# A change to a kernel

A Trainium2 kernel in raw Bass. Each change is traced through the code before it is run; then its result is given, and at the end why.

## The inputs

From the reference program:

~~~python
D_MODEL = 1024
BATCH = 1
SEQ = 256
DEPTH = 1
HEAD_DIM = 64
NSA_HEADS = 8
NSA_KV_HEADS = 2
NSA_GROUP = NSA_HEADS // NSA_KV_HEADS
SB_HEADS = 8
CMP_BLOCK = 32
CMP_STRIDE = 16
CMP_HIDDEN = HEAD_DIM
SEL_BLOCK = 64
SEL_TOPK = 16
WINDOW = 512
NSA_QBLOCK = 64
SB_QBLOCK = 128
N_BUCKETS = 32
MAX_DISTANCE = 128
D_FF = 4 * D_MODEL
EPS = 1e-6
FORCED_BONUS = 1e4
NEG_BLOCK = -1e9
NEG_LOGIT = -1e30
Q_A_W = NSA_HEADS * HEAD_DIM
KV_A_W = NSA_KV_HEADS * HEAD_DIM
GATE_A_W = NSA_HEADS * 3
SB_W = SB_HEADS * HEAD_DIM
IN_SPLITS = (Q_A_W, KV_A_W, KV_A_W, KV_A_W, KV_A_W, KV_A_W, KV_A_W, GATE_A_W, SB_W, SB_W, SB_W, D_MODEL, D_MODEL)
IN_WIDTH = Q_A_W + 6 * KV_A_W + GATE_A_W + 3 * SB_W + 2 * D_MODEL
MEM_LEN = 256
CHUNK = 128
SG_GROUPS = 8
SG_GROUP_DIM = 64
SG_WIDTH = SG_GROUPS * SG_GROUP_DIM
MLA_HEADS = 8
MLA_NOPE = 64
MLA_ROPE = 32
MLA_V = 64
MLA_QK = MLA_NOPE + MLA_ROPE
MLA_Q_RANK = 384
MLA_KV_RANK = 256
MLA_WIDTH = MLA_HEADS * MLA_V
MEM_HEADS = 4
COL_U = 0
def setup_inputs(seed=0):
    out = dict(first_inputs(seed))
    for name, value in second_inputs(seed + 1).items():
        if name != "x":
            out[name + "_2"] = value
    return out
def setup_inputs(seed=0):
    import zlib
    import numpy as np
    out = dict(_drawn_inputs(seed))
    spreads = {}
    factors = {'rel_bias': 3.27,
     'norm1_g': 8.0,
     'norm2_g': 5.325,
     'cmp_k_w1': 3.374,
     'cmp_k_w2': 3.211,
     'q_norm_g': 8.0,
     'k_norm_g': 8.0,
     'ffn1_norm_2': 2.901,
     'mix_norm_2': 2.846,
     'b_gate_2': 21.573,
     'sg_ln_g_2': 39.058,
     'sg_ln_b_2': 64.0,
     'mla_cq_norm_2': 8.0,
     'mla_ckv_norm_2': 8.0,
     'mla_q_norm_2': 8.0,
     'mla_k_norm_2': 8.0,
     'mem_norm_2': 8.0,
     'mem_q_norm_2': 8.0,
     'mem_k_norm_2': 8.0,
     'ffn2_norm_2': 10.623,
     'sg_b_2': 6.536}
    for name, (base, spread) in spreads.items():
        noise = np.random.default_rng([zlib.crc32(name.encode()), seed]).standard_normal(out[name].shape)
        drawn = base * np.exp(spread * noise) if base else spread * noise
        out[name] = __import__('jax').numpy.asarray(drawn.astype(out[name].dtype))
    for name, factor in factors.items():
        out[name] = (out[name] * factor).astype(out[name].dtype)
    return out
~~~

## The kernel

This version passes the check below. Parts that the changes do not touch are left out, as marked.

~~~python
from contextlib import ExitStack
import numpy as np
import concourse.bass as bass
from concourse import mybir
F32 = mybir.dt.float32
F32R = mybir.dt.float32r
I32 = mybir.dt.int32
ACT = mybir.ActivationFunctionType
ALU = mybir.AluOpType
AX = mybir.AxisListType
P = 128
T = 256
TT = T // P
D = 1024
KD = D // P
HD = 64
DFF, DFF2 = 4096, 2816
KF, KF2 = DFF // P, DFF2 // P
NEG = -1e30
EPS = 1e-6
N_CMP = 15
# ... lines 22 to 29 stand in the diff
C_BEFORE = ((0, 1, 2), (3, 4), (5, 6), (7,))
SPATIAL_AT = {2: (0,), 3: (1,), 4: (2,), 5: (3,), 6: (4,), 7: (5,), 8: (6, 7)}
SQ = 3
RING = 6
HALVES = 4
ADA_RING = 3
# ... lines 36 to 58 left out
def stream_chunks():
# ... lines 60 to 75 left out
        stationary("w_in", span(c), full)
    for b in range(4):
        stationary("w_in", span(b * HD, HD) + span((4 + b) * HD, HD), full)
# ... lines 79 to 86 stand in the diff
            stationary("w_in", span(c + b * P), full)
    for m in range(KD):
        stationary("w_up_nsa", span(m * P), [span(b * HD, HD) + span((4 + b) * HD, HD) for b in range(4)])
# ... lines 90 to 116 left out
    for b in range(RAW_GATES):
        stationary("mla_w_ukv_2", span(2 * b * P, HD) + span((2 * b + 1) * P, HD), [span(0), span(P)])
        stationary("w_in_2", span(D_GATE + b * P), full)
    for k in range(2):
        for j in range(4):
            out.append(("mla_w_ukv_2", span(k * P), span(2 * j * P + HD, HD) + span((2 * j + 1) * P + HD, HD)))
# ... lines 123 to 153 left out
def shape_constants():
# ... lines 155 to 176 left out
    buckets = np.zeros((33, 512), np.float32)
    buckets[bucket, np.arange(512)] = dist >= 0
    buckets[32] = np.where(dist >= 0, 0, NEG)
    inv = (np.float32(10000.0) ** (-np.arange(16, dtype=np.float32) / np.float32(16))).astype(np.float32)
    pair = inv[i % 16]
# ... lines 182 to 228 left out
def attn_names():
# ... lines 230 to 245 left out
    for i in range(12):
# ... lines 247 to 249 left out
        out += ["sg{}{}".format(*divmod(n, TT)) for n in SPATIAL_AT.get(i, ())]
# ... lines 251 to 256 left out
def build(nc, stream, ada, x_t, mem_t, cols_d, mats_d, buckets_d, table_d, pos_d, cmp_w2_d,
          cmp_pos_d, sg_w_d, sg_b_d, sg_ln_d, out_t):
    n_slots = stream.shape[0]
    where = plan_psum(proj_names(), attn_names(), long_names())
    with ExitStack() as ctx:
        def sb(name, shape, dt=F32):
            return ctx.enter_context(nc.sbuf_tensor(name, shape, dt))
        def sem(name):
            return ctx.enter_context(nc.semaphore(name))
        psum = [ctx.enter_context(nc.psum_tensor(f"bank{b}", [P, 512], F32)) for b in range(8)]
        rounded_view = {}
        def sb_split(name, shape):
            first = -(-nc.sbuf_base // 32) * 32
            t = sb(name, shape)
            rounded_view[t.name] = nc.alloc_sbuf_tensor_at(name + "_rounded", shape, F32R, offset=first)
            return t
        def R(ap):
            return bass.AP(rounded_view[ap.tensor.name], ap.offset, ap.ap)
# ... lines 275 to 277 left out
        def flat(t):
            return t.rearrange("p a b -> p (a b)")
        def flat4(t):
# ... lines 281 to 291 stand in the diff
        half_column = sb("half_column", [P, 1])
        x = sb("x", [P, KD, T])
        u_both = sb_split("u", [P, 2 * KD, T])
        u, u_lo = u_both[:, 0::2, :], u_both[:, 1::2, :]
        body = sb_split("body", [P, 64, T])
# ... lines 297 to 308 left out
        cmp_sb = attn_a[0:CMP_ROWS, 0, :].rearrange("p (w c) -> p w c", w=2)
# ... lines 310 to 313 left out
        squares = sb("squares", [P, SQ, T])
        log_ms = sb("log_ms", [P, T])
        rinv = sb("rinv", [P, 2, T])
        row_rinv = sb("row_rinv", [P, T])
        part = sb("part", [P, 2, T])
        mem_k = sb("mem_k", [P, 4, T])
        mem_v = sb("mem_v", [P, TT, 512])
        qa = sb("qa", [P, 4, T])
        kcat = sb_split("kcat", [P, 2, 528])
        attn_b_lo2 = flat(kcat[:, :, :])[:, 0:1024].rearrange("p (b t) -> p b t", t=T)
        vcat = sb("vcat", [P, TT, 2, 2, P])
        cmp_tanh = sb("cmp_tanh", [P, 2, 16])
        cmp_turned = sb("cmp_turned", [P, 2, 16])
# ... lines 327 to 334 stand in the diff
        gate_t = sb("gate_t", [P, 8, 6])
        sbw = flat(wide[:, 16:28, :]).rearrange("p (a b c) -> p a b c", a=2, b=4)
        logit = flat(wide[:, 24:32, :]).rearrange("p (a b) -> p a b", a=2)
# ... lines 338 to 343 left out
        stats = sb("stats", [P, 2, 4, 6])
        turned = sb("turned", [P, 2, 2, 512])
        turned_c = turned[:, :, :, 384:512]
        kc_ext = turned[:, :, :, :].rearrange("p a b c -> p (a b c)")[:, 0:4 * (T + 32)].rearrange("p (w h t) -> p w h t", w=2, h=2)
        kc_windows = kc_ext.rearrange("p w h t -> p w (h t)")
        gate_raw = turned[0:24, 1, 1, 0:T]
        row_squares = turned[:, :, :, :].rearrange("p a b c -> p (a b c)").rearrange("p (k t) -> p k t", t=T)
        pos_i = sb("pos_i", [P, T], I32)
        rope_n = row_squares[:, 0:4, :]
# ... lines 353 to 358 stand in the diff
        spare += [flat(wide[:, 4 * i:4 * i + 4, :]) for i in range(6)]
        ada_early = dict(zip(ADA_BY_POOL_QUEUE + ADA_BY_SP_QUEUE + (ADA_LAST,), spare))
        c_spread = flat(mem_k[:, :, :]).rearrange("p (k c) -> p k c", c=P)
        sg_stat = sb("sg_stat", [P, TT, 12])
# ... lines 363 to 365 left out
        ada_full = [sem(f"ada_full{i}") for i in range(ADA_RING)]
# ... lines 367 to 370 left out
        loaded = {n: sem(f"loaded_{n}") for n in ("x", "x_end", "mem", "mem_end", "mem_back", "cols", "mats", "bias_in", "small", "pos", "sg", "bias")}
# ... lines 372 to 396 left out
        lines_cleared = sem("lines_cleared")
        hidden_raw, hidden_rounded, hidden_ready = sem("hidden_raw"), sem("hidden_rounded"), sem("hidden_ready")
        latent_ready, k_pe_ready = sem("latent_ready"), sem("k_pe_ready")
# ... lines 400 to 405 stand in the diff
        act_step, dve_step = sem("act_step"), sem("dve_step")
        def full(eng, name):
            b, k = where[name]
            eng.wait_ge(bank_full[b], k + 1)
        def evacuated(eng, name):
            b, k = where[name]
            eng.wait_ge(bank_free[b], k + 1)
        first_plain = [c[0] for c in stream_chunks()].index("cmp_k_w1") // SLOT
        split_slots = [n for n in range(n_slots) if not first_plain <= n < first_plain + 2 * CMP_CHUNKS // SLOT]
        nth_split = {n: q for q, n in enumerate(split_slots)}
        first_of_pool = nth_split[next(i for i, c in enumerate(stream_chunks()) if c[0] == "w_in" and c[2] == span(C_MB)) // SLOT]
# ... lines 417 to 420 left out
        def gathered_blocks(row):
            return KD - 3 if row in (ROW_1, ROW_3) else KD - 1
# ... lines 423 to 436 left out
        def bank(name):
            return psum[where[name][0]]
        def free(ins, name):
            ins.then_inc(bank_free[where[name][0]], 1)
        def mat(name):
            return mats[:, MAT[name], :]
        def col(name, i=0, rows=slice(0, P)):
# ... lines 444 to 454 left out
        LO, HI = slice(0, 64), slice(64, P)
# ... lines 456 to 459 left out
        def _(sp):
# ... lines 461 to 464 left out
            sp.dma_start(cols[:, :], cols_d).then_inc(loaded["cols"], 16)
            for half, name in ((slice(0, 4), "x"), (slice(4, 8), "x_end")):
                sp.dma_start(x[:, half, :], x_t[:, half, :]).then_inc(loaded[name], 16)
# ... lines 468 to 474 left out
            sp.dma_start(mats[:, 2:, :], mats_d[:, 2:, :]).then_inc(loaded["mats"], 16)
            for r in range(4, RING):
                load(r, r)
            sp.dma_start(buckets, buckets_d).then_inc(loaded["bias_in"], 16)
            sp.dma_start(table[:, :], table_d).then_inc(loaded["bias_in"], 16)
            sp.dma_start(cmp_w2, cmp_w2_d).then_inc(loaded["small"], 16)
            for e, rr in enumerate((LO, HI)):
                sp.dma_start(kc_ext.rearrange("p w h t -> p (w h) t")[rr, :, T - e:T - e + 32],
                             cmp_pos_d[rr, :].unsqueeze(1).to_broadcast([HD, 4, 32])).then_inc(loaded["small"], 16)
            sp.dma_start(pos_i[:, :], pos_d).then_inc(loaded["pos"], 16)
            full(sp, "ada0b")
            for half, name in ((slice(0, 4), "mem"), (slice(4, 8), "mem_end")):
                sp.dma_start(mem_n[:, half, :], mem_t[:, half, :]).then_inc(loaded[name], 16)
# ... lines 488 to 500 left out
        def _(pe):
            at = {"chunk": 0, "owed": 0, "squares": 0}
            def mm(out, lhs, rhs, start=False, stop=False):
                return nc.tensor.matmul(out, lhs, rhs, start=start, stop=stop, skip_group_check=True)
            def claim(name):
                b, k = where[name]
                if k:
                    pe.wait_ge(bank_free[b], k)
                return psum[b]
            def done(ins, name):
                ins.then_inc(bank_full[where[name][0]], 1)
                slot_at[name] = max(at["chunk"] - 1, 0) // SLOT
            def take_plain():
                c = at["chunk"]
                if c % SLOT == 0:
                    i = c // SLOT
                    pe.wait_ge(slot_full[i % RING], 16 * (i // RING + 1))
                at["chunk"] = c + 1
                c %= RING * SLOT
                return ring[:, c * P:(c + 1) * P]
# ... lines 521 to 529 left out
            def give_back(ins, chunk):
                n = chunk // SLOT - at["owed"]
                if n > 0:
                    ins.then_inc(slot_used, n)
                    at["owed"] += n
            def project(name, k, rhs, ready=None):
                ps = claim(name)
                hi, lo = rhs
                for i in range(k):
                    chunk = at["chunk"]
# ... lines 540 to 546 left out
            def project_wide(name, k, rhs, ready=None):
                ps = claim(name)
                hi, lo = rhs
                for i in range(k):
                    chunk = at["chunk"]
# ... lines 552 to 557 left out
            def project_first(name, rhs, rounded, ready, before, halfway=None):
                ps = claim(name)
                hi, lo = rhs
                chunk = at["chunk"]
# ... lines 562 to 575 left out
            def project_tokens(names, k, lhs, width, halfway=None, ready=None):
                ps = [claim(n) for n in names]
                hi, lo = lhs
                for i in range(k):
                    if halfway and i == k // 2:
                        halfway()
                    chunk = at["chunk"]
# ... lines 583 to 602 left out
            def sum_gathered(name, row):
                ps = claim(name)
                pe.wait_ge(row_gathered, row - ROW_1 + 1)
                n = gathered_blocks(row)
                mm(ps[:, 0:T], mat("ones"), row_squares[:, n - 1, :], True)
                for i in range(n, KD):
                    pe.wait_ge(row_squares_ready, row * KD + i + 1)
                    ins = mm(ps[:, 0:T], mat("ones"), row_squares[:, i, :], stop=i == KD - 1)
                done(ins, name)
            def sum_row(name, row, src):
                ps = claim(name)
                for i in range(KD):
                    pe.wait_ge(row_squares_ready, row * KD + i + 1)
                    ins = mm(ps[:, 0:T], mat("ones"), src[:, i, :], i == 0, i == KD - 1)
                done(ins, name)
# ... lines 618 to 621 left out
            def ada_part(j):
                pe.wait_ge(ada_used, ada_steps_through(j))
                name = f"ada{j}"
                done(ada_columns(claim(name), j, 0), name)
            u_parts, hidden_parts, mem_parts = (u, u_lo), (hidden, hidden_lo), (mem_hi, mem_lo)
            def shift_chunk(c):
# ... lines 628 to 630 left out
                ps = bank(name) if two else claim(name)
# ... lines 632 to 634 left out
                if two == 3:
                    done(ins, name)
            def scale_columns(half):
                pe.wait_ge(scale_summed, 8 * half + 8)
                name = f"ada1{'ab'[half]}"
                ps = claim(name)
                for i in range(4 * half, 4 * half + 4):
                    ins = mm(ps[:, i:i + 1], ada_acc[:, 1, i * P:(i + 1) * P], half_column[:, :], True, True)
                done(ins, name)
# ... lines 644 to 655 left out
            ps = claim("mem_ss")
            pe.wait_ge(mem_summed, 3)
            done(mm(ps[:, 0:T], mat("ones"), mem_squares[:, 0, :], True, True), "mem_ss")
            project("ga", KD, u_parts)
            pe.wait_ge(loaded["bias_in"], 32)
            done(mm(claim("bias")[0:8, 0:512], table[:, :], buckets[:, :], True, True), "bias")
            pe.wait_ge(loaded["small"], 48)
            for n in ("kc", "vc", "ks", "kw"):
                project(n, KD, u_parts)
            pe.wait_ge(loaded["mats"], 16)
# ... lines 666 to 670 left out
                project(f"kb{b}", KD, u_parts)
                if b == 0:
                    sum_squares("qa3", "halves")
# ... lines 674 to 692 stand in the diff
                    ps = claim(f"cmp_turn_{n}")
                    done(mm(ps[:, 0:2 * N_CMP], cmp_sb[:, w, :], mats[0:CMP_ROWS, MAT["spread"], 0:2 * N_CMP],
                            True, True), f"cmp_turn_{n}")
                evacuated(pe, "ga")
                ps = claim("ga_turn")
                for t in range(TT):
                    ins = mm(ps[:, t * 24:(t + 1) * 24], gate_raw[:, t * P:(t + 1) * P], mats[0:24, MAT["ident"], 0:24], t == 0, t == TT - 1)
                done(ins, "ga_turn")
            def cmp_out():
                evacuated(pe, "cmp_turn_k")
                ps = claim("cmp_out_k")
                done(mm(ps[:, 0:N_CMP], cmp_w2[:, 0, :], cmp_turned[:, 0, 0:N_CMP], True, True), "cmp_out_k")
                evacuated(pe, "cmp_turn_v")
                ps = claim("cmp_out_v")
                done(mm(ps[0:N_CMP, 0:P], cmp_turned[:, 1, 0:N_CMP], cmp_w2[:, 1, :], True, True), "cmp_out_v")
            def cmp_sum():
                evacuated(pe, "cmp_out_k")
                done(mm(claim("ss_cmp")[:, 0:N_CMP], mat("halves"), cmp_k[:, 1, 0:N_CMP], True, True), "ss_cmp")
            def sb_scores(h):
                evacuated(pe, f"kb{h // 2}")
                evacuated(pe, f"qb{h // 2}")
                ps = claim(f"sbz{h}")
                mm(ps[:, 0:T], pair_k[:, h, 0:P], pair_q[:, h // 2, :], True)
                done(mm(ps[:, T:T + P], pair_k[:, h, P:T], pair_q[:, h // 2, P:T], stop=True), f"sbz{h}")
            def sb_logits(h):
# ... lines 718 to 720 left out
                mm(ps[:, 0:T], mat("neg_suffix"), soft[:, 0:T])
                mm(ps[:, P:T], mat("neg_ones"), soft[:, T:T + P])
                mm(ps[:, T:T + P], mat("neg_suffix"), soft[:, T:T + P])
# ... lines 724 to 726 left out
                masks = R(mat("not_before")).unsqueeze(1).to_broadcast([P, 2, P])
                mm(diagonal, ident_rounded[:, :], masks, stop=True).then_inc(sb_logits_ready, 1)
            def pair_values(b, name, weights):
                ps = claim(name)
                for s, own in enumerate((LO, HI)):
                    mm(ps[own, 0:T], pair_v[:, 0, 2 * b + s, own], weights(s)[:, 0:T], True)
                for s, own in enumerate((LO, HI)):
                    ins = mm(ps[own, P:T], pair_v[:, 1, 2 * b + s, own], weights(s)[:, T:T + P], stop=True)
                done(ins, name)
            def sb_values(b):
                for s in range(2):
                    evacuated(pe, f"sbz{2 * b + s}")
                pair_values(b, f"sbo{b}", lambda s: sbw[:, s, 3, :])
            def nsa_scores(i):
                q0, q1, k = qa[:, i // 2, 0:P], qa[:, i // 2, P:T], kcat[:, i % 2, :]
                ps = claim(f"nsa{i}a")
                mm(ps[:, 0:T], q0, k[:, 0:T], True)
                done(mm(ps[:, T:2 * T], q1, k[:, 272:528], stop=True), f"nsa{i}a")
                ps = claim(f"nsa{i}b")
                mm(ps[:, 0:272], q1, k[:, 0:272], True)
                done(mm(ps[:, 272:288], q0, k[:, T:272], stop=True), f"nsa{i}b")
            def turn_block(ps, at_col, src):
                return nc.tensor.transpose(ps[:, at_col:at_col + P], src, mat("ident"))
# ... lines 750 to 808 left out
            for m in range(KD):
# ... lines 810 to 813 left out
                if m == 0:
                    pe.wait_ge(loaded["mem_back"], 32)
# ... lines 816 to 860 left out
            def sum_k_squares(b):
                for h in (2 * b, 2 * b + 1):
                    pe.wait_ge(k_squares_ready, h + 1)
                    done(mm(claim(f"ss_uk{h}")[:, 0:T], mat("ones"), k_squares[:, 2 * (h % 2) + b % 2, :], True, True),
# ... lines 865 to 875 left out
            def scores(i):
                if i < 8:
                    ps = claim(f"mla{i}")
                    mm(ps[:, 0:P], pair_q[:, i, 0:P], pair_k[:, i, 0:P], True)
                    done(mm(ps[:, P:384], pair_q[:, i, P:T], pair_k[:, i, :], stop=True), f"mla{i}")
                else:
                    h = i - 8
                    evacuated(pe, f"qm{h}")
                    evacuated(pe, f"mem_k{h}")
                    ps = claim(f"mem{h}")
                    mm(ps[:, 0:T], qa[:, h, 0:P], mem_k[:, h, :], True)
                    done(mm(ps[:, T:2 * T], qa[:, h, P:T], mem_k[:, h, :], stop=True), f"mem{h}")
            def turn(i):
                pe.wait_ge(weights_ready, 8 + i + 1)
                w = logit[:, 1 - i % 2, :]
                if i < 8:
                    ps = claim(f"mlat{i}")
                    for j in range(3):
                        ins = turn_block(ps, j * P, w[:, j * P:(j + 1) * P])
                    done(ins, f"mlat{i}")
                else:
                    ps = claim(f"memt{i - 8}")
# ... lines 898 to 901 left out
                    done(ins, f"memt{i - 8}")
            def latent_values(b):
                for s in range(2):
                    evacuated(pe, f"mlat{2 * b + s}")
                pair_values(b, f"mlao{b}", lambda s: turned[:, s, 0, :])
            def memory_values(h):
                w = turned[:, h % 2, 0, :]
                evacuated(pe, f"memt{h}")
                ps = claim(f"memo{h}")
                mm(ps[:, 0:T], mem_v[:, 0, h * P:(h + 1) * P], w[:, 0:T], True)
                done(mm(ps[:, 0:T], mem_v[:, 1, h * P:(h + 1) * P], w[:, T:2 * T], stop=True), f"memo{h}")
            for n in ("uv0", "uv1", "mem_v0", "mem_v1"):
                evacuated(pe, n)
            pe.wait_ge(normed, 16)
            scores(0)
            for b in range(2, 4):
                project(f"su{b}", KD, u_parts)
            def spatial(b, c):
# ... lines 920 to 926 stand in the diff
                    project(f"gate{2 * i + RAW_GATES + 1}", KD, u_parts)
                elif i == 10:
                    pe.wait_ge(sg_ready, 4)
                    for m in range(KD):
                        project(f"br_a{m}", 4, (attn_a, attn_a_lo2))
                else:
                    for m in range(KD):
# ... lines 934 to 939 left out
                        project(f"br_b{m}", 4, (attn_b, attn_b_lo2), (lambda i: evacuated(pe, f"mlao{i}")) if m == 0 else None)
# ... lines 941 to 945 left out
                        memory_values(i - 9)
                    turn(i)
# ... lines 948 to 953 stand in the diff
                first = T if m in (1, 3) else 0
                return bank(f"mix2_{m}")[:, first:first + T]
            def mix_step(m, k):
                chunk = at["chunk"]
                w_hi, w_lo = take()
                give_back(mm(mix_out(m), w_hi, R(merged[:, k, :]), k == 0 and m not in (1, 3)), chunk)
                mm(mix_out(m), w_hi, R(merged_lo2[:, k, :]))
                return mm(mix_out(m), w_lo, R(merged[:, k, :]), stop=k == KD - 1)
            for m in (0, 2, 4, 5):
                claim(f"mix2_{m}")
            for k in range(KD // 2):
                for m in C_BEFORE[k]:
                    project(f"br_c{m}", 4, (attn_c, attn_c_lo2), (lambda i: evacuated(pe, f"memo{i}")) if m == 0 else None)
# ... lines 967 to 969 left out
            for m in range(MIX_EARLY):
# ... lines 971 to 974 left out
                slot_at[f"mix2_{m}"] = (at["chunk"] - 1) // SLOT
# ... lines 976 to 981 left out
        def _(pool):
            def load_ada(n):
                if n < ADA_EARLY + ADA_RING:
                    full(pool, "ada0b")
                else:
                    pool.wait_ge(ada_used, n - ADA_EARLY - ADA_RING + 1)
                pool.dma_start(ada_ring[:, (n - ADA_EARLY) % ADA_RING, :], ada[n]).then_inc(ada_full[(n - ADA_EARLY) % ADA_RING], 16)
# ... lines 989 to 993 left out
            def split_slot(q):
                pool.wait_ge(slot_rounded, q + 1)
                w = slot_weights(split_slots[q])
                pool.tensor_tensor(R(w), w, R(slot_round(q)), ALU.subtract).then_inc(slot_split_by_pool, 1)
            for n in range(ADA_EARLY, ADA_EARLY + ADA_RING):
                load_ada(n)
            evacuated(pool, "bias")
            pool.memset(vcmp, 0.0).then_inc(zeros_ready, 1)
            pool.dma_start(bias_rows, bias_line).then_inc(bias_stored, 16)
# ... lines 1003 to 1007 left out
            pool.dma_start(bias, bass.AP(bias_rows.tensor, bias_rows.offset, [[1, P], [512, 8], [1, T]])
                           ).then_inc(loaded["bias"], 16)
            pool.memset(bias_cmp[:, :, 0, :], NEG).then_inc(bias_cmp_filled, 1)
            pool.wait_ge(bias_cmp_filled, 1)
            pool.wait_ge(loaded["bias"], 16)
            for t, seen in enumerate((P // CMP_STRIDE - 1, N_CMP)):
                pool.tensor_copy(bias_cmp[:, :, t, 0:seen], backwards(bias, (seen - 1) * CMP_STRIDE, seen, CMP_STRIDE)).then_inc(lines_ready, 1)
            for n in range(ADA_EARLY + ADA_RING, ADA_LATE + ADA_RING):
# ... lines 1016 to 1022 left out
            def gather_squares(row, last):
                for i in range(1, gathered_blocks(row)):
                    split_slots_until(f"{last}{i}")
                    pool.wait_ge(row_squares_ready, row * KD + i + 1)
                    ins = pool.tensor_tensor(row_squares[:, i, :], row_squares[:, i - 1, :], row_squares[:, i, :], ALU.add)
                    if i < gathered_blocks(row) - 1:
# ... lines 1029 to 1033 left out
            evacuated(pool, "sbz7")
            pool.wait_ge(mem_stored, 32)
            pool.dma_start(R(mem_hi), mem_parts_kept[0]).then_inc(loaded["mem_back"], 16)
            split_slots_until("mb5")
            pool.wait_ge(logits_ready, 8)
            pool.dma_start(R(mem_lo), mem_parts_kept[1]).then_inc(loaded["mem_back"], 16)
            gather_squares(ROW_1, "mix")
            split_slots_until("mem_v1")
            for n in range(ADA_LATE + ADA_RING, 48):
                load_ada(n)
            pool.wait_ge(ada_used, ada_steps_through(5))
            pool.dma_start(sg_w[:, :, :], sg_w_d).then_inc(loaded["sg"], 16)
# ... lines 1046 to 1053 stand in the diff
                gather_squares(row, last)
            split_slots_until("f2d7")
        @block.scalar
        def _(act):
# ... lines 1058 to 1060 left out
            def round_slot(q, n):
# ... lines 1062 to 1064 left out
                a(R(slot_round(q)), slot_weights(n), ACT.Copy).then_inc(slot_rounded, 1)
# ... lines 1066 to 1069 left out
            def taken(name):
                ahead(name)
                evacuated(act, name)
# ... lines 1073 to 1092 left out
            def row_inv(name, reach=HALVES):
                n_row[0] += 1
                output(name, reach)
                free(a(log_ms[:, :], bank(name)[:, 0:T], ACT.Ln, scale=1.0 / D, bias=col("eps")), name)
                evacuated(act, name)
                a(row_rinv[:, :], log_ms[:, :], ACT.Exp, scale=-0.5).then_inc(row_rinv_ready, 1)
                act.wait_ge(row_rinv_ready, n_row[0])
            def round_row(row, hi, lo):
                for i in range(KD):
                    act.wait_ge(u_normed, (row - (row > ROW_2)) * KD + i + 1)
                    a(R(hi[:, i, :]), lo[:, i, :], ACT.Copy).then_inc(u_rounded, 1)
            def shift_row(row, shift, meanwhile=None):
                for i in range(KD):
                    if meanwhile and i in (2, 6):
                        ahead(meanwhile, i // 6)
                    act.wait_ge(u_normed, (row - (row > ROW_2)) * KD + i + 1)
                    a(R(u[:, i, :]), u_lo[:, i, :], ACT.Identity,
                      bias=mod[:, shift * 8 + i:shift * 8 + i + 1]).then_inc(u_rounded, 1)
            def copy(dst, name, src=None, **kw):
                output(name)
                free(a(dst, bank(name)[:, 0:T] if src is None else src, ACT.Copy, **kw), name)
            def spread_heads(dst, name):
                output(name)
                src = bank(name)[:, :].rearrange("p (b s d) -> p b s d", s=2, d=HD)
                dst = dst.rearrange("p (b s) c -> p b s c", s=2)
                a(dst[:, :, 0, 0:HD], src[:, :, 0, :], ACT.Copy)
                free(a(dst[:, :, 1, HD:P], src[:, :, 1, :], ACT.Copy), name)
            nc.scalar.preload_act_table_set("exp_and_others")
            act.wait_ge(loaded["cols"], 16)
            a(c_act[:, 0, :], cols[:, AT["c"]:AT["c"] + 8], ACT.Tanh, scale=0.5).then_inc(c_tanh_ready, 1)
            nc.scalar.preload_act_table_set("natural_log_exp_and_others")
            act.wait_ge(loaded["x"], 16)
            row_square(merged, x, lambda i: act.wait_ge(loaded["x_end"], 16) if i == KD // 2 else None)
# ... lines 1126 to 1134 left out
            for t in range(TT):
                output(f"vsw{t}")
                src = bank(f"vsw{t}")[:, 0:256].rearrange("p (r s d) -> p r s d", r=2, d=HD)
                a(vcat[:, t, :, 0, 0:HD], src[:, :, 0, :], ACT.Copy)
                free(a(vcat[:, t, :, 1, HD:P], src[:, :, 1, :], ACT.Copy), f"vsw{t}")
            act.wait_ge(loaded["mem"], 16)
            row_square(mem_squares, mem_n, lambda i: act.wait_ge(loaded["mem_end"], 16) if i == KD // 2 else None)
# ... lines 1142 to 1146 left out
            for w, n in enumerate(("kc", "vc")):
                output(n)
                for h, own in enumerate((LO, HI)):
                    for e, rr in enumerate((LO, HI)):
                        ins = a(kc_ext[rr, w, h, 0:T - e], bank(n)[own, e:T], ACT.Copy)
# ... lines 1152 to 1154 left out
            inv_rms("ks", HD, None)
            for b in range(4):
                square(f"qa{b}")
                inv_rms(f"qa{b - 1}" if b else "kw", HD, (lambda: taken((None, "ks", "kw", "qa0")[b])) if b else None)
            inv_rms("qa3", HD, lambda: taken("qa1"))
            act.wait_ge(loaded["mats"], 16)
            a(ident_rounded[:, :], mat("ident"), ACT.Copy).then_inc(mask_rounded, 1)
            a(R(mat("not_before")), mat("not_before"), ACT.Copy).then_inc(mask_rounded, 1)
            for b in range(4):
                output(f"kb{b}")
                ps = bank(f"kb{b}")
                a(pair_k[LO, 2 * b, :], ps[LO, 0:T], ACT.Copy)
                free(a(pair_k[HI, 2 * b + 1, :], ps[HI, 0:T], ACT.Copy), f"kb{b}")
            for b in range(4):
# ... lines 1169 to 1175 stand in the diff
                step(a(w[:, 0, :], bank(f"sbz{h}")[:, 0:384], ACT.Abs))
                step(a(w[:, 0, :], w[:, 0, :], ACT.Exp, scale=-1.0))
                a(w[:, 1, :], w[:, 0, :], ACT.Ln, bias=1.0).then_inc(sb_log_ready, 1)
# ... lines 1179 to 1183 left out
            for h in range(8):
                copy(gates[:, h, :], f"ma{h}")
                if h == 0:
                    nc.scalar.preload_act_table_set("exp_and_others")
                    for w, n in enumerate("kv"):
                        output(f"cmp_turn_{n}")
                        for s, rr in enumerate((LO, HI)):
# ... lines 1191 to 1195 left out
                if h == 1:
                    output("cmp_out_k")
                    a(cmp_k[:, 0, 0:N_CMP], bank("cmp_out_k")[:, 0:N_CMP], ACT.Copy)
# ... lines 1199 to 1202 left out
                    a(vcmp[0:N_CMP, 0, 0:HD], ps[0:N_CMP, 0:HD], ACT.Copy)
                    free(a(vcmp[0:N_CMP, 1, HD:P], ps[0:N_CMP, HD:P], ACT.Copy), "cmp_out_v")
                if h == 2:
                    output("ss_cmp")
                    free(a(cmp_k[:, 2, 0:N_CMP], bank("ss_cmp")[:, 0:N_CMP], ACT.Ln, scale=1.0 / HD, bias=col("eps")), "ss_cmp")
# ... lines 1208 to 1218 left out
            def nsa_exp(i):
                w = logit[:, 1 - i % 2, :]
                at = [w[:, 0:128], w[:, 128:256], w[:, 256:512], w[:, 512:768], w[:, 768:768 + N_CMP], w[:, 784:784 + N_CMP]]
                exps(i, {k: (s, s) for k, s in enumerate(at)})
            nsa_exp(0)
            nc.scalar.preload_act_table_set("exp_and_others")
            for i in range(8):
# ... lines 1226 to 1229 left out
                for br, c in enumerate("sw"):
                    output(f"nsat{i}{c}")
                    ps = bank(f"nsat{i}{c}")
                    a(turned[:, i % 2, br, 0:384], ps[:, 0:384], ACT.Copy)
                    free(a(turned_c[0:N_CMP, i % 2, br, :], ps[0:N_CMP, 384:512], ACT.Copy), f"nsat{i}{c}")
# ... lines 1235 to 1237 left out
            def round_merged(before, lo, first=None, then=None):
                for m in range(KD):
# ... lines 1240 to 1244 left out
                    a(R(merged[:, m, :]), lo[:, m, :], ACT.Copy).then_inc(merged_rounded, 1)
# ... lines 1246 to 1249 left out
            def round_hidden(i):
                a(R(hidden[:, i, :]), hidden_lo[:, i, :], ACT.Copy).then_inc(hidden_rounded, 1)
# ... lines 1252 to 1266 left out
            def copy_half(dst, name):
                output(name)
                a(dst, bank(name)[:, T:2 * T], ACT.Copy).then_inc(half_copied, 1)
            for m in range(KF):
# ... lines 1271 to 1275 left out
                else:
                    copy_half(part[:, m % 2, :], f"w1_{m}")
# ... lines 1278 to 1283 stand in the diff
                if after is None:
                    ahead(f"{last}{i}")
                evacuated(act, f"{last}{i}")
                a(R(u[:, i, :]), x[:, i, :], ACT.Copy, scale=col(gain, i)).then_inc(u_rounded, 1)
# ... lines 1288 to 1314 left out
            def round_raw(i):
                taken(f"f1d{i}")
                a(R(raw[:, i, :]), x[:, i, :], ACT.Copy, scale=col("mix_norm_2", i)).then_inc(raw_rounded, 1)
# ... lines 1318 to 1326 left out
            def latent_block(i, name, gain, k):
                square(name)
                free(a(latent[:, i, :], bank(name)[:, 0:T], ACT.Copy, scale=col(gain, k)), name)
# ... lines 1330 to 1426 left out
        def _(dve):
# ... lines 1428 to 1430 left out
            def split_slot(q, n):
# ... lines 1432 to 1435 left out
                v.tensor_tensor(R(w), w, R(slot_round(q)), ALU.subtract).then_inc(slot_split, 1)
# ... lines 1437 to 1459 left out
            def norm_row(hi, lo, src, gain, row, shift=None, meanwhile=None):
                dve.wait_ge(row_rinv_ready, row + 1)
# ... lines 1462 to 1466 left out
                for i in range(KD):
                    dve.wait_ge(u_rounded, row * KD + i + 1)
# ... lines 1469 to 1476 left out
            def ada_step():
# ... lines 1478 to 1482 left out
                dve.wait_ge(ada_full[r], 16 * (n // ADA_RING + 1))
# ... lines 1484 to 1510 left out
            v.memset(mat("ones"), 1.0).then_inc(ones_ready, 1)
# ... lines 1512 to 1515 left out
            v.tensor_scalar(c_spread, c_act[:, 1, :].unsqueeze(2).to_broadcast([P, KD, P]), 0.5, None, ALU.mult).then_inc(c_spread_ready, 1)
            v.tensor_scalar(half_bias[:, :], cols[:, AT["b_gate_2"]:AT["b_gate_2"] + 24], 0.5, None, ALU.mult).then_inc(half_bias_ready, 1)
            def scale_chunk(chunk):
                half, two = divmod(chunk, 4)
                acc = ada_acc[:, 1, half * 512:(half + 1) * 512]
                dve.wait_ge(ada_early_full[1, chunk], 16)
                for e in range(2):
# ... lines 1523 to 1525 left out
                    else:
                        dve.wait_ge(scale_summed, 2 * chunk + e)
# ... lines 1528 to 1548 left out
            def low_part_of_u(i):
                dve.wait_ge(u_rounded, ROW_X * KD + i + 1)
                v.scalar_tensor_tensor(out=R(u_lo[:, i, :]), in0=u_lo[:, i, :], scalar=mod[:, i:i + 1], in1=R(u[:, i, :]),
                                       op0=ALU.add, op1=ALU.subtract).then_inc(u_ready, 1)
# ... lines 1553 to 1690 left out
            dve.wait_ge(loaded["bias"], 16)
# ... lines 1692 to 1708 left out
            def rest_of_merged(n, m, lo):
                dve.wait_ge(merged_rounded, n + 1)
                v.tensor_tensor(R(lo[:, m, :]), lo[:, m, :], R(merged[:, m, :]), ALU.subtract).then_inc(merged_ready, 1)
            def rest_of_hidden(n, i):
                dve.wait_ge(hidden_rounded, n + 1)
                v.tensor_tensor(R(hidden_lo[:, i, :]), hidden_lo[:, i, :], R(hidden[:, i, :]), ALU.subtract).then_inc(hidden_ready, 1)
# ... lines 1715 to 1743 left out
            def rope_steps():
                dve.wait_ge(loaded["pos"], 16)
# ... lines 1746 to 1766 left out
            def add_half(dst, name, copies):
                dve.wait_ge(half_copied, copies)
                free(v.tensor_tensor(dst, bank(name)[:, 0:T], dst, ALU.add), name)
                evacuated(dve, name)
            steps = rope_steps()
            for m in range(KF):
# ... lines 1773 to 1779 left out
                else:
                    output(f"w1_{m}")
                    add_half(part[:, m % 2, :], f"w1_{m}", m - W1_WIDE + 1)
                    v.scalar_tensor_tensor(out=hidden_lo[:, m, :], in0=part[:, m % 2, :], scalar=0.0, in1=part[:, m % 2, :],
# ... lines 1784 to 1789 stand in the diff
                full(dve, name)
                halves = bank(name)[:, :].rearrange("p (h t) -> p h t", h=2)
# ... lines 1792 to 1794 left out
            def add_and_split(last, gate, gain, row, reach_later=False):
                def low_part(i):
                    dve.wait_ge(u_rounded, row * KD + i + 1)
                    v.scalar_tensor_tensor(out=R(u_lo[:, i, :]), in0=x[:, i, :], scalar=gain[:, i:i + 1], in1=R(u[:, i, :]),
                                           op0=ALU.mult, op1=ALU.subtract).then_inc(u_ready, 1)
# ... lines 1800 to 1810 left out
                evacuated(dve, f"{last}{KD - 1}")
                low_part(KD - 1)
            add_and_split("w2_", lambda m: mod[:, 40 + m:41 + m], gains("ffn1_norm_2"), ROW_2)
            def raw_low_part(i):
                dve.wait_ge(raw_rounded, i + 1)
                v.scalar_tensor_tensor(out=R(raw_lo[:, i, :]), in0=x[:, i, :], scalar=gains("mix_norm_2")[:, i:i + 1],
                                       in1=R(raw[:, i, :]), op0=ALU.mult, op1=ALU.subtract).then_inc(raw_ready, 1)
# ... lines 1818 to 1823 left out
            def swiglu(p, row, before):
                dve.wait_ge(row_rinv_ready, row + 1)
# ... lines 1826 to 1839 left out
                for m in range(KD):
# ... lines 1841 to 1844 left out
                    if row == ROW_2 and m:
                        raw_low_part(m - 1)
                if row == ROW_2:
# ... lines 1848 to 1852 left out
            for first, n, last, sums, meanwhile in ((0, 3, "cq2", "ss_cq", "ckv1"), (3, 2, "ckv1", "ss_ckv", "qm0")):
# ... lines 1854 to 1856 left out
                for i in range(first, first + n):
# ... lines 1858 to 1866 left out
                    v.tensor_tensor(R(lo), lo, R(z), ALU.subtract).then_inc(latent_ready, 1)
# ... lines 1868 to 1906 left out
                step(v.bn_stats(sg_stat[:, t, 0:6], sg_v[:, t, :]))
                ins = v.bn_aggr(sg_stat[:, t, 6:8], sg_stat[:, t, 0:6])
            ins.then_inc(sg_var_ready, 1)
# ... lines 1910 to 1916 stand in the diff
                    step(v.tensor_tensor(s, s, sg_ln[:, 0, :], ALU.mult))
                    v.tensor_tensor(s, s, sg_ln[:, 1, :], ALU.add).then_inc(sg_ln_ready, 1)
            def logits(i):
# ... lines 1920 to 1922 left out
                if i < 8:
# ... lines 1924 to 1927 left out
                    v.scalar_tensor_tensor(out=w[:, 0:P], in0=ps[:, 0:P], scalar=scale, in1=mat("not_after"), op0=ALU.mult, op1=ALU.add)
                    v.tensor_scalar(w[:, P:T], ps[:, P:T], scale, None, ALU.mult)
                    free(v.scalar_tensor_tensor(out=w[:, T:384], in0=ps[:, T:384], scalar=scale, in1=mat("not_after"),
# ... lines 1931 to 1959 left out
            def spatial_output(b, c):
                if c == 0:
                    taken(f"su{b}")
                name = f"sg{b}{c}"
                output(name)
                for s, rr in enumerate((LO, HI)):
# ... lines 1966 to 1968 left out
                if c == TT - 1:
                    taken(name)
                    step(v.tensor_copy(R(attn_a[:, b, :]), attn_a_lo2[:, b, :]))
                    v.tensor_tensor(R(attn_a_lo2[:, b, :]), attn_a_lo2[:, b, :], R(attn_a[:, b, :]), ALU.subtract).then_inc(sg_ready, 1)
# ... lines 1973 to 2014 left out
def lay_out(a):
# ... lines 2016 to 2023 left out
    for n in ("cmp_k_w1", "cmp_v_w1"):
        pairs = sq[n].reshape(2 * CMP_CHUNKS, P, HD)
# ... lines 2026 to 2035 left out
    mats, buckets, consts = shape_constants()
# ... lines 2037 to 2076 left out
~~~

## The check

Each version is built for the chip and then run in the instruction-level simulator with its race detector on. The run must end, and the outputs must be finite and agree with the reference within bounds. A version can fail by a data race, a semaphore race, a deadlock, NaN or inf, wrong values, a read of memory that it has not written, or a refusal by the build. The simulator fills memory that was never written with NaN and refuses most reads of bytes that still belong to an earlier tile. The race detector takes semaphore waits and drains, with what follows from them, as order. Queue order serves between TensorE's matmuls and transposes, except in the row-tile case below; on another engine it does not order a compute instruction's write after an earlier compute instruction's read, whatever the distance. It also counts as data races, when nothing orders them, two engines on one PSUM bank and 32-partition quadrant, reads included; two matmuls from different row tiles of one tiling mode into one bank and quadrant; and two Pool instructions in which different Q7 cores both read or both write the same 16 partitions, the cores being counted from each operand's start partition. A wait on an engine's compute instruction covers its earlier compute instructions. Most reads of SBUF or PSUM bytes last written under another tensor's name are refused, padding included.

## Change 1, to the kernel above

~~~diff
--- before.py
+++ after.py
@@ -22,8 +22,11 @@
 CMP_CHUNKS = 8
 CMP_ROWS = 35
 CMP_STRIDE = 16
+CMP_OWN = (slice(0, CMP_ROWS), slice(64, 64 + CMP_ROWS))
 SLOT = 8
 RAW_GATES = 4
+SG_B_ROWS = (0, 32)
+SG_B_AT = 14
 MIX_BANKS = (3, 3, 4, 4, 5, 6)
 W1_WIDE = 9
 MIX_EARLY = len(MIX_BANKS)
@@ -79,8 +82,8 @@
     for c in (C_KB, C_QB):
         for b in range(4):
             stationary("w_in", span(c + b * P), full)
-    for name in ("cmp_k_w1", "cmp_v_w1"):
-        for j in range(CMP_CHUNKS):
+    for j in range(CMP_CHUNKS):
+        for name in ("cmp_k_w1", "cmp_v_w1"):
             out.append((name, j, None))
     for c in (C_MA, C_MB):
         for b in range(KD):
@@ -281,11 +284,12 @@
             return t.rearrange("p a b c d -> p (a b c d)")
         ring = sb_split("ring", [P, RING * SLOT * P])
         rounded = sb_split("rounded", [P, HALVES * SLOT * P])
-        ada_ring = sb("ada_ring", [P, ADA_RING, D])
+        ada_ring = sb_split("ada_ring", [P, ADA_RING, D])
         ada_acc = sb_split("ada_acc", [P, 2, D])
         mod = sb("mod", [P, 48])
         mats = sb_split("mats", [P, len(MATRICES), P])
         ident_rounded = sb("ident_rounded", [P, P], F32R)
+        ones_rounded = ident_rounded[0:64, :]
         cols = sb("cols", [P, N_COLS])
         half_bias = sb("half_bias", [P, 24])
         c_act = sb("c_act", [P, 2, 8])
@@ -327,8 +331,8 @@
         cmp_k = sb("cmp_k", [P, 4, 16])
         pair_v = sb("pair_v", [P, TT, 8, P])
         bias_cmp = sb("bias_cmp", [P, 8, TT, N_CMP])
-        lines = sb("lines", [P, 1024])
-        buckets, bias_line, sg_b = lines[0:33, 0:512], lines[0:8, 512:1024], lines[0:1, :]
+        lines = sb_split("lines", [P, 1024])
+        buckets, bias_line = lines[0:33, 0:512], lines[0:8, 512:1024]
         vcmp = lines[:, 0:256].rearrange("p (s c) -> p s c", s=2)
         table = sb("table", [33, 8])
         gate_tanh = sb("gate_tanh", [P, TT, 24])
@@ -353,6 +357,7 @@
         rope = ada_ring[:, 0, :].rearrange("p (b t) -> p b t", t=T)
         sg_w = ada_ring[:, 1, :].rearrange("p (g t) -> p g t", t=P)
         sg_ln = ada_ring[:, 2, :].rearrange("p (w f) -> p w f", w=2)
+        sg_b_rounded = ada_ring[0:64, 0, :]
         spare = [ada_ring[:, i, :] for i in range(ADA_RING)]
         spare += [flat(bias[:, 0:4, :]), flat(bias[:, 4:8, :]), flat(attn_b), flat(qa[:, :, :]), flat(mem_v[:, :, :])]
         spare += [flat(pair_q[:, 4 * i:4 * i + 4, :]) for i in range(2)]
@@ -400,6 +405,7 @@
         rope_angle_ready, rope_ready = sem("rope_angle_ready"), sem("rope_ready")
         sg_var_ready, sg_dev_ready, sg_ln_ready = sem("sg_var_ready"), sem("sg_dev_ready"), sem("sg_ln_ready")
         sg_ready = sem("sg_ready")
+        sg_b_hi_ready, sg_b_ready = sem("sg_b_hi_ready"), sem("sg_b_ready")
         branches_added = sem("branches_added")
         gelu_ready, raw_gate_ready = sem("gelu_ready"), sem("raw_gate_ready")
         ones_ready = sem("ones_ready")
@@ -674,19 +680,20 @@
             for b in range(4):
                 project(f"qb{b}", KD, u_parts)
             ada_part(2)
-            for w, n in enumerate("kv"):
-                evacuated(pe, n + "c" if n == "v" else "kc")
-                name = f"cmp_hid_{n}"
-                ps = claim(name)
-                for i in range(CMP_CHUNKS):
-                    chunk = at["chunk"]
-                    pair = take_plain()
-                    for j in (2 * i, 2 * i + 1):
-                        ins = mm(ps[0:CMP_ROWS, 0:HD], kc_windows[:, w, 2 * j:2 * j + 545:CMP_STRIDE],
-                                 pair[:, j % 2 * HD:(j % 2 + 1) * HD], j == 0, j == 2 * CMP_CHUNKS - 1)
-                    if i < CMP_CHUNKS - 1:
-                        give_back(ins, chunk)
-                done(ins, name)
+            evacuated(pe, "kc")
+            evacuated(pe, "vc")
+            hid = [claim(f"cmp_hid_{n}")[CMP_OWN[w], 0:HD] for w, n in enumerate("kv")]
+            for i in range(CMP_CHUNKS):
+                chunk = at["chunk"]
+                pairs = [take_plain(), take_plain()]
+                for j in (2 * i, 2 * i + 1):
+                    for w, n in enumerate("kv"):
+                        ins = mm(hid[w], kc_windows[:, w, 2 * j:2 * j + 545:CMP_STRIDE],
+                                 pairs[w][:, j % 2 * HD:(j % 2 + 1) * HD], j == 0, j == 2 * CMP_CHUNKS - 1)
+                        if j == 2 * CMP_CHUNKS - 1:
+                            done(ins, f"cmp_hid_{n}")
+                if i < CMP_CHUNKS - 1:
+                    give_back(ins, chunk)
             def cmp_turn():
                 for w, n in enumerate("kv"):
                     evacuated(pe, f"cmp_hid_{n}")
@@ -920,7 +927,7 @@
                 name = f"sg{b}{c}"
                 ps = claim(name)
                 mm(ps[:, 0:T], sg_v[:, c, b * P:(b + 1) * P], sg_w[:, 2 * b:2 * b + 2, :], True)
-                done(mm(ps[:, 0:T], mat("ones"), lines[:, b * T:(b + 1) * T], stop=True), name)
+                done(mm(ps[:, 0:T], ones_rounded, R(lines[0:64, b * T:(b + 1) * T]), stop=True), name)
             for i in range(12):
                 if i < 10:
                     project(f"gate{2 * i + RAW_GATES}", KD, u_parts)
@@ -948,6 +955,7 @@
                 if i == 2:
                     pe.wait_ge(sg_ln_ready, TT)
                     pe.wait_ge(sg_w_ready, 1)
+                    pe.wait_ge(sg_b_ready, 1)
                 for n in SPATIAL_AT.get(i, ()):
                     spatial(*divmod(n, TT))
             def mix_out(m):
@@ -1046,8 +1054,9 @@
             pool.dma_start(sg_ln[:, :, :], sg_ln_d).then_inc(loaded["sg"], 16)
             pool.memset(lines[:, :], 0.0).then_inc(lines_cleared, 1)
             pool.wait_ge(lines_cleared, 1)
-            pool.dma_start(sg_b, sg_b_d).then_inc(loaded["sg"], 16)
-            pool.wait_ge(loaded["sg"], 48)
+            for row in SG_B_ROWS:
+                pool.dma_start(lines[row:row + 1, :], sg_b_d).then_inc(loaded["sg"], 16)
+            pool.wait_ge(loaded["sg"], 64)
             pool.affine_select(out=sg_w[:, :, :], in_=sg_w[:, :, :], compare_op=ALU.is_ge, fill=0.0, base=0,
                                pattern=[[0, 8], [1, P]], channel_multiplier=-1).then_inc(sg_w_ready, 1)
             for row, last in ((ROW_2, "w2_"), (ROW_3, "f1d"), (ROW_4, "mix2_")):
@@ -1169,7 +1178,7 @@
                 copy(pair_q[:, b, :], f"qb{b}", scale=HD ** -0.5)
             for w, n in enumerate("kv"):
                 copy(cmp_sb[:, w, :].rearrange("p (r c) -> p r c", r=2), f"cmp_hid_{n}",
-                     bank(f"cmp_hid_{n}")[0:CMP_ROWS, 0:HD].unsqueeze(1).to_broadcast([CMP_ROWS, 2, HD]))
+                     bank(f"cmp_hid_{n}")[CMP_OWN[w], 0:HD].unsqueeze(1).to_broadcast([CMP_ROWS, 2, HD]))
             def sb_log(h):
                 output(f"sbz{h}")
                 w = sbw[:, h % 2, :, :]
@@ -1278,6 +1287,9 @@
                 if m:
                     act.wait_ge(hidden_raw, m)
                     round_hidden(m - 1)
+                if m == SG_B_AT:
+                    act.wait_ge(loaded["sg"], 64)
+                    a(R(sg_b_rounded), lines[0:64, :], ACT.Copy).then_inc(sg_b_hi_ready, 1)
             act.wait_ge(hidden_raw, KF)
             round_hidden(KF - 1)
             def round_and_square(row, last, i, gain, after):
@@ -1784,6 +1796,11 @@
                                            op0=ALU.max, op1=ALU.mult).then_inc(hidden_raw, 1)
                 if m:
                     rest_of_hidden(m - 1, m - 1)
+                if m == SG_B_AT + 1:
+                    dve.wait_ge(sg_b_hi_ready, 1)
+                    v.tensor_copy(ones_rounded, mat("ones")[0:64, :])
+                    v.tensor_copy(R(lines[0:32, :]), R(sg_b_rounded[0:32, :]))
+                    v.tensor_tensor(R(lines[32:64, :]), lines[32:64, :], R(sg_b_rounded[32:64, :]), ALU.subtract).then_inc(sg_b_ready, 1)
             rest_of_hidden(KF - 1, KF - 1)
             dve.wait_ge(mod_ready, 4)
             def add_both(name, m, gate):
@@ -1910,7 +1927,7 @@
             def sg_norm():
                 ahead("su3")
                 dve.wait_ge(sg_dev_ready, 1)
-                dve.wait_ge(loaded["sg"], 48)
+                dve.wait_ge(loaded["sg"], 64)
                 for t in range(TT):
                     s = sg_v[:, t, :]
                     step(v.tensor_scalar(s, s, sg_stat[:, t, 6:7], sg_stat[:, t, 9:10], ALU.subtract, ALU.mult))
~~~

### Trace

1. The hunks, in order.
- Constants: `CMP_OWN` = partitions 0:35 and 64:99; `SG_B_ROWS` = (0, 32); `SG_B_AT` = 14.
- `stream_chunks`: the cmp chunks are interleaved k0, v0, k1, v1, ... instead of k0..k7, v0..v7.
- `ada_ring` and `lines` become `sb_split`; `ones_rounded` = `ident_rounded[0:64, :]`; `sg_b_rounded` = `ada_ring[0:64, 0, :]`, the bytes of `rope`.
- New semaphores `sg_b_hi_ready`, `sg_b_ready`.
- PE: `cmp_hid_k` and `cmp_hid_v` are claimed together and accumulated alternately; `give_back` comes once per two chunks.
- PE `spatial`: the bias matmul is `ones_rounded` by `R(lines[0:64, ...])`, after a wait on `sg_b_ready`.
- Pool: `sg_b_d` is loaded into rows 0 and 32 of `lines`; `loaded["sg"]` goes from 48 to 64.
- ACT: the `cmp_hid` copy reads `CMP_OWN[w]`; at m = 14 it rounds `lines[0:64]` into `R(sg_b_rounded)`.
- DVE: at m = 15, three new instructions; `sg_norm` waits for 64.

2. Do the chunks match? Trip i takes chunks 2i and 2i+1 of the plain run, which are k_i and v_i; `pairs[w]` picks them with w = 0, 1. With `SLOT` = 8, trips 0..3 lie in the first plain slot and 4..7 in the second. `take_plain` waits on `slot_full` at c = 0 and c = 8. `first_plain` still finds `cmp_k_w1` first, and the run is still 16 chunks.

3. `give_back(ins, chunk)`: at i = 4, `chunk` is the first of the second slot, so the first slot is returned on the last matmul of trip 4. At i = 6, j ends at 13 and `ins` carries no `done`. At i = 7 `give_back` is skipped, so no matmul carries two increments. The Trainium skill, "TensorE: Matmul & The Clock Gate", states that matmuls start and end in program order, so the increment covers the earlier readers of the slot.

4. Two claims at once: can `claim("cmp_hid_v")` wait on a `bank_free` that only `cmp_hid_k` releases? That happens only if both share a bank. `plan_psum` is left out. With separate banks, the groups are k on partitions 0:35 (quadrants 0, 1) and v on 64:99 (quadrants 2, 3); each has `start` at j = 0, and the written-bits cannot interfere. Both matmuls contract over partitions 0:128, so no second row tile arises. The printed lines show no fault here.

5. The ACT copy for w = 1 reads PSUM partitions 64:99 and writes `cmp_sb` partitions 0:35. The read matches what `hid[1]` wrote, all 35 rows by 64 columns, and starts at partition 64, a quadrant start. `copy` calls `output(name)` before it.

6. `loaded["sg"]`: `sg_w`, `sg_ln` and two rows of `lines` give 4 × 16 = 64. Pool, ACT and DVE all wait for the full 64, so partial counts cannot meet the wait. The two row DMAs follow `lines_cleared` and write different partitions.

7. Can the new ACT wait deadlock? Pool issues the `sg` DMAs after `ada_used` reaches `ada_steps_through(5)` and after `split_slots_until("mem_v1")`. If `mem_v1` were projected after `w1_14` and Pool split slots there, those splits would depend on ACT's `round_slot`, which stands behind the new wait. The position of `mem_v1` in the stream and the pacing of the ada steps are left out, so no cycle is shown by the printed lines.

8. Does ACT's write to `ada_ring[0:64, 0, :]` collide with an ada read? It follows `loaded["sg"]` = 64, whose DMAs follow `ada_used` through part 5, the same wait that frees slots 1 and 2. The ada readers of slot 0 are thereby ordered before it.

9. Does it collide with `rope`? `rope` is slot 0 on all partitions. `steps = rope_steps()` is created just before the `w1` loop on DVE, and where the steps are drawn is left out. If rope results were written before m = 14, ACT would overwrite them; if written after m = 15, they would overwrite bytes that the new DVE instructions read. The third new instruction increments `sg_b_ready`, but no printed DVE line waits on it; only PE does. `add_half` has `evacuated(dve, name)`, a wait on a later DVE instruction, at m = 16 (`W1_WIDE` = 9, so the `else` branch presumably holds), and by the check's rule that wait covers the earlier DVE instructions. A later rope write is thus ordered; whether there is an earlier one cannot be decided from the page.

10. The three DVE instructions among themselves. The first writes `ident_rounded[0:64]`, the second `lines[0:32]`, the third reads and writes `lines[32:64]`: disjoint bytes. ACT's read of `lines[0:64]` is ordered before the writes by `sg_b_hi_ready`, and through ACT's wait so are the DMAs and the memset. The third has both inputs starting at partition 32, so the same-quadrant rule for two SBUF inputs holds.

11. Is the last reader of `ident_rounded` ordered before the overwrite? The printed reader is the `diagonal` matmul in `sb_logits`. DVE at m = 15 has passed `output(f"w1_{m}")`, a wait on a much later matmul, which covers it. No later printed line reads the identity in rounded form; `turn_block` uses `mat("ident")`.

12. Names. ACT writes under `ada_ring_rounded` and DVE reads `R(sg_b_rounded...)`, the same name. ACT and the third DVE instruction read `lines` as written by the memset and DMAs under `lines`. PE reads `R(lines[0:64])`; rows 0:32 and 32:64 were both last written under `lines_rounded`, all 1024 columns. `ones_rounded` is written and read under `ident_rounded`. Later reads of `rope` under `ada_ring` need a rope write after m = 15, the same open point as step 9.

13. Values. Row 0 holds hi(b), row 32 holds b − hi(b), the other rows are 0. Ones over 64 rows sum to b in every output partition. Both operands are `F32R` on partitions 0:64, output 128 partitions by 256 columns.

14. Does the new matmul conflict with its neighbour? The first matmul in `spatial` contracts over 128 rows with `start`; the second over 64 rows at row 0, into the same bank. The Trainium skill, "PSUM — Partial Sum Buffer", names the collision for different row tiles of one tiling mode; these two have different row sizes and share array rows 0:64. The second accumulates onto bits that the first set across all four quadrants. PE waits for `sg_b_ready` at i = 2, before `SPATIAL_AT[2]`.

15. Space: `sb_split` aliases the same offset, so no SBUF is added; two semaphores are added.

16. Weighing. No printed line shows a certain fault. The open places are the timing of the rope steps against slot 0 (a race or a name refusal), the new ACT wait on Pool, and the bank plan for the double claim. The riskiest new access is ACT's write into `sg_b_rounded`, closed against ada by `act.wait_ge(loaded["sg"], 64)` and against DVE by `dve.wait_ge(sg_b_hi_ready, 1)`. The forecast is a pass, with a race on the `rope` bytes as the likeliest alternative.

Verdict before the run: it passes the check (chance of passing: 57 in 100).

### Result

The version passed the check. It also gave the right result on a Trainium2 chip.

## Why change 1 passed

A near version read memory that it had not written, or went out of bounds:

~~~text
RuntimeError: Attempt to read data for sbuf tensor mats_rounded_53 (id: 16) accessed memory that's potentially conflicting with
  - mats (line 266, 
~~~

From that version to this one:

~~~diff
--- before.py
+++ after.py
@@ -290,4 +290,5 @@
         mats = sb_split("mats", [P, len(MATRICES), P])
         ident_rounded = sb("ident_rounded", [P, P], F32R)
+        ones_rounded = ident_rounded[0:64, :]
         cols = sb("cols", [P, N_COLS])
         half_bias = sb("half_bias", [P, 24])
@@ -927,5 +928,5 @@
                 ps = claim(name)
                 mm(ps[:, 0:T], sg_v[:, c, b * P:(b + 1) * P], sg_w[:, 2 * b:2 * b + 2, :], True)
-                done(mm(ps[:, 0:T], R(mat("ones")[0:64, :]), R(lines[0:64, b * T:(b + 1) * T]), stop=True), name)
+                done(mm(ps[:, 0:T], ones_rounded, R(lines[0:64, b * T:(b + 1) * T]), stop=True), name)
             for i in range(12):
                 if i < 10:
@@ -1798,4 +1799,5 @@
                 if m == SG_B_AT + 1:
                     dve.wait_ge(sg_b_hi_ready, 1)
+                    v.tensor_copy(ones_rounded, mat("ones")[0:64, :])
                     v.tensor_copy(R(lines[0:32, :]), R(sg_b_rounded[0:32, :]))
                     v.tensor_tensor(R(lines[32:64, :]), lines[32:64, :], R(sg_b_rounded[32:64, :]), ALU.subtract).then_inc(sg_b_ready, 1)
~~~

The weakest place is the new float32r bias matmul in `spatial`, because both operands must be read under the name that last wrote their bytes. The check states the rule: most reads of bytes last written under another tensor's name are refused.

The near version used `R(mat("ones")[0:64, :])`. `R` reads through the alias that `sb_split` names `name + "_rounded"`, while the printed writer, `v.memset(mat("ones"), 1.0)`, writes under `mats`. The message names that pair of tensors, `mats_rounded_53` against `mats`. It prints no instruction, but the diff identifies the reader: this matmul is the only read under `mats_rounded` that the diff removes. The passing kernel's `R(mat("not_before"))` read is protected by `a(R(mat("not_before")), mat("not_before"), ACT.Copy)`, which rewrites those bytes under the rounded name.

This version reads `ones_rounded`, which is `ident_rounded[0:64, :]`. `v.tensor_copy(ones_rounded, mat("ones")[0:64, :])` reads `mats` under its own name and writes under `ident_rounded`. The increment of `sg_b_ready` stands on a later DVE instruction, so `pe.wait_ge(sg_b_ready, 1)` covers the copy. The overwrite of the identity follows its printed reader, the `diagonal` matmul, through `output(f"w1_{m}")`.

The refusal is a rule of the checker. Both names cover the same bytes holding 1.0; no chip run of the near version is shown.

The trace in hindsight. Step 12 decided it: `ones_rounded` is written and read under `ident_rounded`, and `R(lines[0:64])` is rewritten under `lines_rounded` on rows 0:32 and 32:64. Steps 10 and 11 closed the ordering of those writes. The counts hold: 4 × 16 = 64 on `loaded["sg"]`, and chunks 8 and 9 at trip 4.

Steps 4, 7 and 9 rested on left-out lines (`plan_psum`, the place of `mem_v1`, the rope steps), and step 9 guessed the `else` branch. The pass settles these for the checker: no deadlock at the double claim or the new ACT wait, and no race or refusal on the `rope` bytes. It also settles step 14's 64-row matmul.

To carry over. When a change turns a matmul operand into an `R(...)` view of an `sb_split` tensor, find the last writer of those bytes and check that it wrote under the `_rounded` name, constants set by `memset` included.
